# Final layer norm: the last scale-and-shift of two row tiles moved from the Vector engine to GpSimd, with the output stores reordered

A Trainium2 kernel in raw Bass, reviewed for correctness before it was run.

## The reference

~~~python
import math
import jax, jax.numpy as jnp
from jax import lax
import numpy as np
D_MODEL = 1024
BATCH = 1
SEQ = 1024
DEPTH = 1
CTX_LEN = 256
GRID_W = 64
D_MIX = D_MODEL
D_LRU = D_MIX // 2
LRU_BLOCKS = 8
LRU_BLOCK_W = D_LRU // LRU_BLOCKS
CONV_W = 4
LRU_C = 8.0
GLA_HEADS = 4
D_GLA_V = D_MIX - D_LRU
D_GLA_K = D_GLA_V // 2
GLA_DK = D_GLA_K // GLA_HEADS
GLA_DV = D_GLA_V // GLA_HEADS
GATE_RANK = 16
GATE_TAU = 16.0
GLA_CHUNK = 64
N_EXPERTS = 32
TOP_K = 4
D_EXPERT = D_MODEL
SWIGLU_LIMIT = 7.0
SWIGLU_ALPHA = 1.702
MOE_BLOCK = 128
N_MOD = 6
DEEPNORM_ALPHA = (2.0 * DEPTH) ** 0.25
DEEPNORM_BETA = (8.0 * DEPTH) ** -0.25
LN_EPS = 1e-5
RMS_EPS = 1e-6
SPLIT_SIZES = (D_LRU, D_LRU, D_GLA_K, D_GLA_K, D_GLA_V, D_GLA_V, GATE_RANK)
D_IN = sum(SPLIT_SIZES)
SPLIT_POINTS = tuple(sum(SPLIT_SIZES[:i + 1]) for i in range(len(SPLIT_SIZES) - 1))
kernel_name = "hymba_rglru_gla_moe_dit_layer"
f32 = jnp.float32
def layer_norm(x, g, b):
    xf = x.astype(f32)
    mu = xf.mean(-1, keepdims=True)
    var = jnp.square(xf - mu).mean(-1, keepdims=True)
    return ((xf - mu) * lax.rsqrt(var + LN_EPS) * g.astype(f32) + b.astype(f32)).astype(x.dtype)
def ada_mod(cvec, w, b):
    m = jax.nn.silu(cvec) @ w + b
    return jnp.split(m[..., None, :], N_MOD, axis=-1)
def modulate(x, shift, scale):
    return x * (1.0 + scale) + shift
def centred_dwconv(u, w, b):
    pad_l = CONV_W // 2
    pad_r = CONV_W - 1 - pad_l
    L = u.shape[-2]
    up = jnp.pad(u, [(0, 0)] * (u.ndim - 2) + [(pad_l, pad_r), (0, 0)])
    out = b
    for tap in range(CONV_W):
        out = out + up[..., tap:tap + L, :] * w[tap]
    return out
def to_col_major(t, rows):
    B_, L, C = t.shape
    return t.reshape(B_, rows, GRID_W, C).transpose(0, 2, 1, 3).reshape(B_, L, C)
def from_col_major(t, rows):
    B_, L, C = t.shape
    return t.reshape(B_, GRID_W, rows, C).transpose(0, 2, 1, 3).reshape(B_, L, C)
def _linear_combine(left, right):
    a_l, b_l = left
    a_r, b_r = right
    return a_l * a_r, a_r * b_l + b_r
def rglru_scan(u, h0, w_a, b_a, w_x, b_x, lam):
    B_, L, _ = u.shape
    ub = u.reshape(B_, L, LRU_BLOCKS, LRU_BLOCK_W)
    r = jax.nn.sigmoid(jnp.einsum('blnc,ncd->blnd', ub, w_a).reshape(B_, L, D_LRU) + b_a)
    i = jax.nn.sigmoid(jnp.einsum('blnc,ncd->blnd', ub, w_x).reshape(B_, L, D_LRU) + b_x)
    log_a = (-LRU_C * jax.nn.softplus(-lam.astype(f32))) * r.astype(f32)
    a = jnp.exp(log_a)
    b = jnp.sqrt(-jnp.expm1(2.0 * log_a)) * (i * u).astype(f32)
    b = b.at[:, 0].add(a[:, 0] * h0)
    _, h = lax.associative_scan(_linear_combine, (a, b), axis=1)
    return h
def gla_chunked(q, k, v, log_alpha, s0):
    B_, H, L, _ = q.shape
    n = L // GLA_CHUNK
    def chunks(t):
        return t.astype(f32).reshape(B_, H, n, GLA_CHUNK, t.shape[-1])
    qc, kc, vc, lac = chunks(q), chunks(k), chunks(v), chunks(log_alpha)
    bcum = jnp.cumsum(lac, axis=-2)
    btot = bcum[..., -1:, :]
    q_dec = qc * jnp.exp(bcum)
    k_dec = kc * jnp.exp(-bcum)
    k_end = kc * jnp.exp(btot - bcum)
    mask = jnp.tril(jnp.ones((GLA_CHUNK, GLA_CHUNK), dtype=bool))
    scores = jnp.where(mask, jnp.einsum('bhnik,bhnjk->bhnij', q_dec, k_dec), 0.0)
    o_intra = jnp.einsum('bhnij,bhnjv->bhniv', scores, vc)
    chunk_kv = jnp.einsum('bhnjk,bhnjv->bhnkv', k_end, vc)
    decay_tot = jnp.exp(btot[..., 0, :])
    def step(s, inp):
        dec, kv = inp
        return dec[..., None] * s + kv, s
    s_final, s_starts = lax.scan(step, s0, (jnp.moveaxis(decay_tot, 2, 0), jnp.moveaxis(chunk_kv, 2, 0)))
    s_starts = jnp.moveaxis(s_starts, 0, 2)
    o_inter = jnp.einsum('bhnik,bhnkv->bhniv', q_dec, s_starts)
    o = (o_intra + o_inter).reshape(B_, H, L, GLA_DV)
    return o, s_final
def mix_stream(u, rows, lru_init, gla_init, w_in, conv_w, conv_b, lru_wa, lru_ba, lru_wx, lru_bx,
               lru_lam, gla_wa, gla_ba):
    B_, L, _ = u.shape
    proj = u @ w_in
    x_lru, gate_lru, q, k, v, g, a_low = jnp.split(proj, SPLIT_POINTS, axis=-1)
    if rows is None:
        x_lru = centred_dwconv(x_lru, conv_w, conv_b)
    else:
        x_lru = centred_dwconv(x_lru.reshape(B_, rows, GRID_W, D_LRU), conv_w, conv_b).reshape(B_, L, D_LRU)
        q, k, v, a_low = (to_col_major(t, rows) for t in (q, k, v, a_low))
    def heads(t):
        return t.reshape(B_, L, GLA_HEADS, -1).transpose(0, 2, 1, 3)
    qh = heads(q) * (GLA_DK ** -0.5)
    kh = heads(k)
    vh = heads(v)
    lru_states, gla_states, h_dirs, o_dirs = [], [], [], []
    for d in range(2):
        xs = x_lru if d == 0 else jnp.flip(x_lru, 1)
        h = rglru_scan(xs, lru_init[d], lru_wa[d], lru_ba[d], lru_wx[d], lru_bx[d], lru_lam[d])
        lru_states.append(h[:, -1])
        h_dirs.append(h if d == 0 else jnp.flip(h, 1))
        la = heads(jax.nn.log_sigmoid((a_low @ gla_wa[d] + gla_ba[d]).astype(f32)) / GATE_TAU)
        seqs = (qh, kh, vh, la) if d == 0 else tuple(jnp.flip(t, 2) for t in (qh, kh, vh, la))
        o, s = gla_chunked(*seqs, gla_init[d])
        gla_states.append(s)
        o_dirs.append(o if d == 0 else jnp.flip(o, 2))
    h_lru = h_dirs[0] + h_dirs[1]
    o_gla = (o_dirs[0] + o_dirs[1]).transpose(0, 2, 1, 3).reshape(B_, L, D_GLA_V)
    if rows is not None:
        o_gla = from_col_major(o_gla, rows)
    return (h_lru, gate_lru, o_gla, g), jnp.stack(lru_states), jnp.stack(gla_states)
def merge_heads(h_lru, gate_lru, o_gla, g, gla_norm_g, w_out):
    y_lru = h_lru * jax.nn.gelu(gate_lru.astype(f32))
    B_, L, _ = o_gla.shape
    oh = o_gla.reshape(B_, L, GLA_HEADS, GLA_DV)
    oh = oh * lax.rsqrt(jnp.mean(jnp.square(oh), -1, keepdims=True) + RMS_EPS)
    y_gla = oh.reshape(B_, L, D_GLA_V) * gla_norm_g.astype(f32) * jax.nn.silu(g.astype(f32))
    y = jnp.concatenate([y_lru, y_gla], axis=-1).astype(w_out.dtype)
    return y @ w_out
def moe_ffn(h, w_router, b_router, w_gate, b_gate, w_up, b_up, w_down, b_down):
    B_, L, D = h.shape
    xt = h.reshape(-1, D)
    T = xt.shape[0]
    logits = (xt @ w_router + b_router).astype(f32)
    top_v, top_i = lax.top_k(logits, TOP_K)
    top_w = jax.nn.softmax(top_v, axis=-1)
    n_assign = T * TOP_K
    expert_flat = top_i.reshape(-1)
    token_flat = jnp.arange(n_assign, dtype=jnp.int32) // TOP_K
    w_flat = top_w.reshape(-1)
    order = jnp.argsort(expert_flat)
    e_sorted = expert_flat[order]
    counts = jnp.bincount(expert_flat, length=N_EXPERTS)
    starts = jnp.cumsum(counts) - counts
    padded = (counts + MOE_BLOCK - 1) // MOE_BLOCK * MOE_BLOCK
    pad_ends = jnp.cumsum(padded)
    pad_starts = pad_ends - padded
    rank = jnp.arange(n_assign, dtype=jnp.int32) - starts[e_sorted]
    dest = pad_starts[e_sorted] + rank
    n_blocks = -(-(n_assign + N_EXPERTS * (MOE_BLOCK - 1)) // MOE_BLOCK)
    n_rows = n_blocks * MOE_BLOCK
    row_token = jnp.zeros((n_rows,), jnp.int32).at[dest].set(token_flat[order])
    row_weight = jnp.zeros((n_rows,), f32).at[dest].set(w_flat[order])
    block_expert = jnp.minimum(
        jnp.searchsorted(pad_ends, jnp.arange(n_blocks, dtype=jnp.int32) * MOE_BLOCK, side='right'),
        N_EXPERTS - 1)
    def expert_block(args):
        tok, e = args
        xb = xt[tok]
        gate = jnp.minimum(xb @ w_gate[e] + b_gate[e], SWIGLU_LIMIT)
        up = jnp.clip(xb @ w_up[e] + b_up[e], -SWIGLU_LIMIT, SWIGLU_LIMIT)
        act = (up + 1.0) * gate * jax.nn.sigmoid(SWIGLU_ALPHA * gate)
        return act @ w_down[e] + b_down[e]
    y_rows = lax.map(expert_block, (row_token.reshape(n_blocks, MOE_BLOCK), block_expert))
    y_rows = y_rows.reshape(n_rows, D) * row_weight[:, None].astype(y_rows.dtype)
    y = jnp.zeros_like(xt).at[row_token].add(y_rows.astype(xt.dtype))
    return y.reshape(B_, L, D)
def setup_inputs(seed: int = 0) -> dict:
    key = jax.random.key(seed)
    ks = jax.random.split(key, 32)
    nrm = lambda k, shape, s: jax.random.normal(k, shape, f32) * s
    a_init = jax.random.uniform(ks[13], (DEPTH, 2, D_LRU), f32, 0.9, 0.999)
    root = a_init ** (1.0 / LRU_C)
    lru_lam = jnp.log(root) - jnp.log1p(-root)
    return {
        "x": nrm(ks[0], (BATCH, SEQ, D_MODEL), 1.0),
        "c": nrm(ks[1], (BATCH, D_MODEL), 1.0),
        "ctx": nrm(ks[2], (BATCH, CTX_LEN, D_MODEL), 1.0),
        "c_ctx": nrm(ks[3], (D_MODEL,), 1.0),
        "w_ada": nrm(ks[4], (DEPTH, D_MODEL, N_MOD * D_MODEL), 0.5 * D_MODEL ** -0.5),
        "b_ada": nrm(ks[5], (DEPTH, N_MOD * D_MODEL), 0.02),
        "w_in": nrm(ks[6], (DEPTH, D_MODEL, D_IN), D_MODEL ** -0.5),
        "conv_w": nrm(ks[7], (DEPTH, CONV_W, D_LRU), CONV_W ** -0.5),
        "conv_b": nrm(ks[8], (DEPTH, D_LRU), 0.02),
        "lru_wa": nrm(ks[9], (DEPTH, 2, LRU_BLOCKS, LRU_BLOCK_W, LRU_BLOCK_W), LRU_BLOCK_W ** -0.5),
        "lru_ba": nrm(ks[10], (DEPTH, 2, D_LRU), 0.02),
        "lru_wx": nrm(ks[11], (DEPTH, 2, LRU_BLOCKS, LRU_BLOCK_W, LRU_BLOCK_W), LRU_BLOCK_W ** -0.5),
        "lru_bx": nrm(ks[12], (DEPTH, 2, D_LRU), 0.02),
        "lru_lam": lru_lam,
        "gla_wa": nrm(ks[14], (DEPTH, 2, GATE_RANK, D_GLA_K), GATE_RANK ** -0.5),
        "gla_ba": nrm(ks[15], (DEPTH, 2, D_GLA_K), 0.1),
        "gla_norm_g": 1.0 + nrm(ks[16], (DEPTH, D_GLA_V), 0.02),
        "w_out": nrm(ks[17], (DEPTH, D_MIX, D_MODEL), DEEPNORM_BETA * D_MIX ** -0.5),
        "ln1_g": 1.0 + nrm(ks[18], (DEPTH, D_MODEL), 0.02),
        "ln1_b": nrm(ks[19], (DEPTH, D_MODEL), 0.02),
        "w_router": nrm(ks[20], (DEPTH, D_MODEL, N_EXPERTS), D_MODEL ** -0.5),
        "b_router": nrm(ks[21], (DEPTH, N_EXPERTS), 0.01),
        "w_gate": nrm(ks[22], (DEPTH, N_EXPERTS, D_MODEL, D_EXPERT), D_MODEL ** -0.5),
        "b_gate": nrm(ks[23], (DEPTH, N_EXPERTS, D_EXPERT), 0.02),
        "w_up": nrm(ks[24], (DEPTH, N_EXPERTS, D_MODEL, D_EXPERT), D_MODEL ** -0.5),
        "b_up": nrm(ks[25], (DEPTH, N_EXPERTS, D_EXPERT), 0.02),
        "w_down": nrm(ks[26], (DEPTH, N_EXPERTS, D_EXPERT, D_MODEL), DEEPNORM_BETA * D_EXPERT ** -0.5),
        "b_down": nrm(ks[27], (DEPTH, N_EXPERTS, D_MODEL), 0.02),
        "ln2_g": 1.0 + nrm(ks[28], (DEPTH, D_MODEL), 0.02),
        "ln2_b": nrm(ks[29], (DEPTH, D_MODEL), 0.02),
    }
def reference(x, c, ctx, c_ctx, w_ada, b_ada, w_in, conv_w, conv_b, lru_wa, lru_ba, lru_wx, lru_bx,
              lru_lam, gla_wa, gla_ba, gla_norm_g, w_out, ln1_g, ln1_b, w_router, b_router, w_gate,
              b_gate, w_up, b_up, w_down, b_down, ln2_g, ln2_b):
    B_ = x.shape[0]
    rows = x.shape[1] // GRID_W
    zero_lru = jnp.zeros((2, B_, D_LRU), f32)
    zero_gla = jnp.zeros((2, B_, GLA_HEADS, GLA_DK, GLA_DV), f32)
    for l in range(DEPTH):
        sh1, sc1, g1, sh2, sc2, g2 = ada_mod(c, w_ada[l], b_ada[l])
        sh1c, sc1c, g1c, sh2c, sc2c, g2c = ada_mod(c_ctx[None], w_ada[l], b_ada[l])
        mix_params = (w_in[l], conv_w[l], conv_b[l], lru_wa[l], lru_ba[l], lru_wx[l], lru_bx[l],
                      lru_lam[l], gla_wa[l], gla_ba[l])
        raw_ctx, lru_ctx_state, gla_ctx_state = mix_stream(
            modulate(ctx, sh1c, sc1c), None, zero_lru, zero_gla, *mix_params)
        raw_lat, _, _ = mix_stream(
            modulate(x, sh1, sc1), rows, lru_ctx_state, gla_ctx_state, *mix_params)
        y = merge_heads(*raw_lat, gla_norm_g[l], w_out[l])
        x = layer_norm(DEEPNORM_ALPHA * x + g1 * y, ln1_g[l], ln1_b[l])
        moe_params = (w_router[l], b_router[l], w_gate[l], b_gate[l], w_up[l], b_up[l], w_down[l], b_down[l])
        x = layer_norm(DEEPNORM_ALPHA * x + g2 * moe_ffn(modulate(x, sh2, sc2), *moe_params),
                       ln2_g[l], ln2_b[l])
        if l < DEPTH - 1:
            y_c = merge_heads(*raw_ctx, gla_norm_g[l], w_out[l])
            ctx = layer_norm(DEEPNORM_ALPHA * ctx + g1c * y_c, ln1_g[l], ln1_b[l])
            ctx = layer_norm(DEEPNORM_ALPHA * ctx + g2c * moe_ffn(modulate(ctx, sh2c, sc2c), *moe_params),
                             ln2_g[l], ln2_b[l])
    return x
_drawn_inputs = setup_inputs
def setup_inputs(seed=0):
    import zlib
    import numpy as np
    out = dict(_drawn_inputs(seed))
    spreads = {}
    factors = {'ctx': 4.037,
     'conv_b': 3.101,
     'lru_ba': 64.0,
     'lru_bx': 119.883,
     'gla_wa': 4.223,
     'gla_ba': 8.0,
     'gla_norm_g': 37.414,
     'b_router': 32.773,
     'b_gate': 31.714,
     'b_up': 43.958,
     'b_down': 8.0,
     'ln2_g': 7.34,
     'ln2_b': 21.507}
    for name, (base, spread) in spreads.items():
        noise = np.random.default_rng([zlib.crc32(name.encode()), seed]).standard_normal(out[name].shape)
        drawn = base * np.exp(spread * noise) if base else spread * noise
        out[name] = __import__('jax').numpy.asarray(drawn.astype(out[name].dtype))
    for name, factor in factors.items():
        out[name] = (out[name] * factor).astype(out[name].dtype)
    return out
~~~

## The kernel before

This version passed the check below.

Parts that the change does not touch are left out, as marked.

~~~python
import math
from contextlib import ExitStack
import concourse.bass as bass
from concourse import mybir
ALU = mybir.AluOpType
ACT = mybir.ActivationFunctionType
AX_X = mybir.AxisListType.X
F32 = mybir.dt.float32
I32 = mybir.dt.int32
U32 = mybir.dt.uint32
P = 128
BANK = 512
ds = bass.ds
class Chain:
    def __init__(self, eng, sem):
        self.eng, self.sem, self.n = eng, sem, 0
    def link(self, ins):
        self.n += 1
        ins.then_inc(self.sem, 1)
        self.eng.wait_ge(self.sem, self.n)
def layer(nc, x, c, ctx, c_ctx, w_ada, b_ada, w_in, conv_w, conv_b, lru_wa, lru_ba, lru_wx, lru_bx,
          lru_lam, gla_wa, gla_ba, gla_norm_g, w_out, ln1_g, ln1_b, w_router, b_router, w_gate,
          b_gate, w_up, b_up, w_down, b_down, ln2_g, ln2_b, out):
    SEQ, D = x.shape[1], x.shape[2]
    CTX = ctx.shape[1]
    L = SEQ + CTX
    GRID_W = 64
    ROWS = SEQ // GRID_W
    KD = D // P
    NT, NTC = SEQ // P, CTX // P
    D_LRU = conv_w.shape[2]
    JL = D_LRU // P
    DK, DV = 64, 128
    HEADS = (D - D_LRU) // DV
    PAIRS = HEADS // 2
    RANK = gla_wa.shape[2]
    CH = 64
    NCH, NCHC = SEQ // CH, CTX // CH
    NE, TOPK = w_router.shape[2], 4
    ALPHA = 2.0 ** 0.25
    LN_EPS, RMS_EPS = 1e-5, 1e-6
    LIMIT, SWIGLU = 7.0, 1.702
    HT, QR = 64, 32
    QW = D // 4
    MAXJ = NE - 1 + SEQ * TOPK // P
    OUTER, INNER = 16, 4
    assert OUTER * INNER >= MAXJ + 1
    JOBS = OUTER * INNER
    JW = JOBS + 4
    GUP, DNP = 8, 4
    NC = 8
    J_TYP, J_ORD, J_E, J_FIRST, J_LIVE, J_NJ, J_STORED, J_THREE = range(8)
    TROWS = OUTER * INNER + 4
    NOTOKEN = 1 << 20
    segs_all = [(0, 512), (512, 1024), (1024, L)]
    segs_lat = segs_all[:2]
    h2_dram = nc.dram_tensor("h2_rows", [SEQ, D], F32).ap()
    acc_dram = nc.dram_tensor("stream_rows", [SEQ, D], F32).ap()
    tab_dram = nc.dram_tensor("job_table", [P, NC], I32).ap()
    ctxs = ExitStack()
    with ctxs:
        def sb(name, shape, dt=F32):
            return ctxs.enter_context(nc.sbuf_tensor(name, shape, dt))
        def sem(name):
            return ctxs.enter_context(nc.semaphore(name))
# ... lines 66 to 77 left out
        C_C, C_CTX, C_BADA, C_CONVW, C_CONVB = 0, 8, 16, 32, 48
        C_BA, C_BX, C_LAM, C_GBA, C_GN, NPAR = 52, 60, 68, 76, 80, 84
        AW = 45056
# ... lines 81 to 94 left out
        O_YT, O_XL, O_QT, O_KT, O_V, O_AL, O_U, O_L, O_W, O_Z = (
            0, 8192, 13312, 15360, 17920, 23040, 24320, 34560, 39680, 42752)
        YT = reg(O_YT, KD, SEQ)
        XL = reg(O_XL, JL, L)
        QT = reg(O_QT, PAIRS, SEQ)
        KT = reg(O_KT, PAIRS, L)
        V = reg(O_V, NT + NTC, HEADS * DV)
        AL = reg(O_AL, L)
        wada1 = [reg(off, 2, 4 * BANK) for off in (0, 4096, O_U, O_U + 4096)]
        AS = 2 * P
# ... lines 105 to 111 left out
        WRING = 3
# ... lines 113 to 122 left out
        NSLOT = 2 + NCH
# ... lines 124 to 138 left out
        O_RT = o
        o = O_X1 + 18432
        OH = reg(o, NT, TOPK, NE); o += 1024
# ... lines 142 to 146 left out
        ixf = reg(o, NT, 8); o += 64
        ev = reg(o, NT, TOPK); o += 32
        iot = reg(o, NE); o += 32
        assert o <= AW
        o = 18432
        tmpO = reg(o, NT, TOPK, NE); o += 1024
        Gx = reg(o, NT, NE); o += 256
        rt = reg(o, 16, NE); o += 512
        pos, posi = reg(o, NT, TOPK), reg(o + 32, NT, TOPK).bitcast(I32); o += 64
        slotf, jobf = reg(o, NT, TOPK), reg(o + 32, NT, TOPK); o += 64
        loi, hii = reg(o, NT, TOPK).bitcast(I32), reg(o + 32, NT, TOPK).bitcast(I32); o += 64
        empty = reg(o, 4, JOBS); o += 4 * JOBS
        over = reg(o, NT, NE); o += 256
# ... lines 160 to 166 left out
        assert o <= 24576
        slot_is = reg(O_X1, NT, TOPK, P)
        job_is = reg(O_X1 + 4096, NT, TOPK, JOBS, 2)
        lw = lruw[:, :, :].rearrange("p a b -> p (a b)")
        topw = lw[:, 512:544].rearrange("p (t k) -> p t k", t=NT)
# ... lines 172 to 184 left out
        CW = D // 4
        tok_g = reg(O_X1 + 18432, 4, JW).bitcast(I32)
        gidx = lw[:, 1808:1812].bitcast(U32)
        slots = masks[:, 0, :].bitcast(F32)
        jobcol = masks[:, 1, 0:JOBS].bitcast(F32)
        tabc = small[:, 32:32 + NC].bitcast(I32)
        st, mv = small[:, 0:12], small[:, 12:14]
        ln_sum, ln_neg, ln_sq, ln_std, ln_r = (small[:, c:c + NT] for c in (16, 24, 40, 48, 56))
        fmask = reg(AW - P, P)
        eps_ln, eps_rms = sb("eps_ln", [P, 1]), sb("eps_rms", [P, 1])
        csil = sb("csil", [P, KD, 2])
        wa_sb = sb("wa_sb", [P, 2, 2 * P])
        decay = sb("decay", [P, 2, 2, NCH + NCHC])
        ssq, rr = par[:, C_BADA:C_BADA + 2 * NT], par[:, C_C:C_C + 2 * NT]
        ring = [reg(2048 * q, 2, D) for q in range(GUP + DNP)]
        o = O_X1 + 8192
        xg = reg(o, D); o += 1024
        xT = reg(o, KD, P); o += 1024
        gb = reg(o, D); o += 1024
        ub = reg(o, D); o += 1024
        sg = reg(o, D); o += 1024
        aT = reg(o, KD, P); o += 1024
        yb = reg(o, D); o += 1024
        ebias = reg(o, 3, D); o += 3072
        assert o <= AW
        xacc = reg(16384, 2, D)
        brow = adarow[0:1, 0:3, :].rearrange("p a b -> p (a b)")
        mod2 = ada1[:, :, :, :].rearrange("p a b c -> p (a b c)")[:, 0:2 * KD].rearrange("p (s k) -> p s k", s=2)
        fin = reg(0, NT, D)
        ln2r = reg(8192, 2, D)
        lnx = reg(10240, 2, D)
        EARLY = 4
        last_is = reg(O_X1 + 4096, EARLY, P)
        last_tok = lw[:, 620:621]
        psall = ctxs.enter_context(nc.psum_tensor("psall", [P, 8 * BANK], F32))
        ps = [psall[:, i * BANK:(i + 1) * BANK] for i in range(8)]
        psG, psU = psall[:, 0:2 * BANK], psall[:, 2 * BANK:4 * BANK]
        psT, psY = psall[:, 4 * BANK:6 * BANK], psall[:, 6 * BANK:8 * BANK]
        FULL = [(0, P, 0, 0, D)]
        HALF = [(HT * j, HT * j + HT, 0, BANK * j, BANK) for j in range(2)]
        QUARTER = [(QR * j, QR * j + QR, BANK, QW * j, QW) for j in range(4)]
        JOB_KINDS = {4: (FULL, 0, D), 3: (HALF + QUARTER, 0, BANK + QW), 2: (HALF, 0, BANK), 1: (QUARTER, BANK, BANK + QW)}
        QUARTER_AT = {1: 0, 3: HT}
        settled = sem("settled")
        var_ready, std_ready = sem("var_ready"), sem("std_ready")
        vch, ach, pch = sem("vector_chain"), sem("scalar_chain"), sem("pool_chain")
        const_ready = sem("const_ready")
        d_par, d_lruw, d_bada, d_wv = sem("d_par"), sem("d_lruw"), sem("d_bada"), sem("d_wv")
        d_wada = [sem(f"d_wada{i}") for i in range(4)]
        d_adaw, ada2_mm, arow1_out, arow1_ready, ada_summed = (
            sem("d_adaw"), sem("ada2_mm"), sem("arow1_out"), sem("arow1_ready"), sem("ada_summed"))
        d_x = [sem(f"d_x{i}") for i in range(3)]
        d_win = [sem(f"d_win{i}") for i in range(WRING)]
        par_turned, par_ready, cs_ready = sem("par_turned"), sem("par_ready"), sem("cs_ready")
        ada_used, ada1_ready, adarow_done = sem("ada_used"), sem("ada1_ready"), sem("adarow_done")
        x_turned, uT_act, uT_dve = sem("x_turned"), sem("uT_act"), sem("uT_dve")
        proj_done, proj_act, proj_dve, conv_started = sem("proj_done"), sem("proj_act"), sem("proj_dve"), sem("conv_started")
        lru_mm, lru_sig, lru_exp, lru_b2, lru_sqrt, lru_ix, lru_done, cl_ready = (
            sem("lru_mm"), sem("lru_sig"), sem("lru_exp"), sem("lru_b2"), sem("lru_sqrt"), sem("lru_ix"),
            sem("lru_done"), sem("cl_ready"))
        lru_cb, gated = sem("lru_cb"), sem("gated")
        z_mm, z_min, z_abs, z_log, cum_step, ends_in = (
            sem("z_mm"), sem("z_min"), sem("z_abs"), sem("z_log"), sem("cum_step"), sem("ends_in"))
# ... lines 248 to 260 left out
        x_scaled, x_stored = sem("x_scaled"), [sem("x_stored0"), sem("x_stored1")]
        iota_ready, top_exp_in, top_exp, tab_stored, tab_ready = (
            sem("iota_ready"), sem("top_exp_in"), sem("top_exp"), sem("tab_stored"), sem("tab_ready"))
        tab_col, moe_clear, mod_turned = sem("tab_col"), sem("moe_clear"), sem("mod_turned")
        y_biased, w_now = sem("y_biased"), sem("w_now")
        d_gu = [sem(f"d_gu{q}") for q in range(GUP)]
        d_dn = [sem(f"d_dn{q}") for q in range(DNP)]
# ... lines 268 to 275 left out
        d_fin = [sem(f"d_fin{t}") for t in range(NT)]
        d_ln2, ln2_scaled, fin_ready, fin_stored = (
            sem("d_ln2"), sem("ln2_scaled"), sem("fin_ready"), sem("fin_stored"))
        row_mid, row_sq = sem("row_mid"), sem("row_sq")
        JB = 5
        CQ, CK, CV = 2 * D_LRU, 2 * D_LRU + PAIRS * P, 2 * D_LRU + 2 * PAIRS * P
        CG = CV + HEADS * DV
        CA = CG + HEADS * DV
# ... lines 284 to 289 left out
        tiles += [("g", j, CG + j * P, P) for j in range(HEADS)]
        for n, (kind, j, c0, w) in enumerate(tiles):
            if n == JL:
                jobs += [("v", T, None, None) for T in range(NT + NTC)]
# ... lines 294 to 300 left out
        NPA, NPV = counts
        job_of = {(k, j, s): i for i, (k, j, s, _) in enumerate(jobs)}
        plan, at_job, at_ada, NADA = [("job", i) for i in range(3)], 3, 0, 16
        for lstep in range(2 * JL):
# ... lines 305 to 337 left out
        NS = NCHC + NCH
        def settle(eng):
            eng.sem_inc(settled, 1)
        KEY_GROUPS = [(0, [(0, t) for t in range(4)]), (1, [(0, t) for t in range(4, 8)]),
                      (2, [(0, 8), (0, 9), (1, 8), (1, 9)]), (3, [(1, t) for t in range(4)]),
                      (0, [(1, t) for t in range(4, 8)])]
        STATE_GROUPS = [list(range(8)), list(range(8, 16)), list(range(16, NS - 1))]
# ... lines 345 to 357 left out
        def _(sp):
# ... lines 359 to 419 left out
            sp.dma_start(xres[:, 0], x[0, 0:P, :]).then_inc(d_xres[0], 16)
            for i, v in enumerate((ln1_g, ln1_b)):
                sp.dma_start(ln1r[:, i], v.partition_broadcast(P).rearrange("p a n -> p (a n)")).then_inc(d_ln1, 16)
            sp.dma_start(wrt, w_router[0].rearrange("(k p) e -> p k e", p=P)).then_inc(d_rt, 16)
# ... lines 424 to 447 left out
            sp.wait_ge(tab_stored, 16)
            sp.dma_start(tab[0:1, :], tab_dram[0:TROWS].rearrange("a b -> (a b)").unsqueeze(0)).then_inc(tab_ready, 16)
            sp.wait_ge(tab_ready, 16)
            def dn_pieces(e, u):
# ... lines 452 to 455 left out
            def bias_rows(e):
                for g, b_v in enumerate((b_gate, b_up)):
                    sp.dma_start(brow[:, g * D:(g + 1) * D], b_v[0][ds(e, 1)]).then_inc(d_bias, 16)
            def down_row(e):
# ... lines 460 to 464 left out
            with sp.Fori(0, OUTER) as o4:
                live = sp.value_load(tab[0:1, ds(o4 * (INNER * NC) + J_LIVE, 1)], min_val=0, max_val=1)
                with sp.If(live > 0):
                    with sp.Fori(0, INNER) as i4:
                        u = o4 * INNER + i4
                        nxt = sp.value_load(tab[0:1, ds(u * NC + (2 * NC + J_FIRST), 1)], min_val=0, max_val=1)
                        with sp.If(nxt > 0):
                            e = sp.value_load(tab[0:1, ds(u * NC + (2 * NC + J_E), 1)], min_val=0, max_val=NE - 1)
                            spread = sp.value_load(tab[0:1, ds(u * NC + (NC + J_ORD), 1)], min_val=16, max_val=16 * NE)
                            sp.wait_ge(bias_spread, spread)
                            settle(sp)
                            bias_rows(e)
                            gu_pieces(e, u)
                        now = sp.value_load(tab[0:1, ds(u * NC + (NC + J_FIRST), 1)], min_val=0, max_val=1)
                        with sp.If(now > 0):
                            ed = sp.value_load(tab[0:1, ds(u * NC + (NC + J_E), 1)], min_val=0, max_val=NE - 1)
                            with sp.If(u > 0):
                                spread = sp.value_load(tab[0:1, ds(u * NC + J_ORD, 1)], min_val=16, max_val=16 * NE)
                                sp.wait_ge(bdn_spread, spread)
                                settle(sp)
                            down_row(ed)
                            dn_pieces(ed, u)
                        sp.nop()
                    sp.nop()
            njobs = sp.value_load(tab[0:1, J_NJ:J_NJ + 1], min_val=SEQ * TOPK // P, max_val=MAXJ)
            others = sp.value_load(tab[0:1, ds(njobs * NC + J_STORED, 1)], min_val=16, max_val=16 * P)
            sp.wait_ge(gu_used, njobs * GUP)
            settle(sp)
            for i, v in enumerate((ln2_g, ln2_b)):
                sp.dma_start(ln2r[:, i], v.partition_broadcast(P).rearrange("p a n -> p (a n)")).then_inc(d_ln2, 16)
            sp.wait_ge(y_stored, others)
            settle(sp)
            for t in range(EARLY):
                sp.dma_start(fin[:, t], acc_dram[t * P:(t + 1) * P, :]).then_inc(d_fin[t], 16)
            sp.wait_ge(y_stored, njobs * 16)
            settle(sp)
            for t in range(EARLY, NT):
                sp.dma_start(fin[:, t], acc_dram[t * P:(t + 1) * P, :]).then_inc(d_fin[t], 16)
            for t in range(NT):
                sp.wait_ge(fin_ready, t + 1)
                sp.dma_start(out[0, t * P:(t + 1) * P, :], fin[:, t]).then_inc(fin_stored, 16)
            sp.wait_ge(fin_stored, 16 * NT)
        def gate_up(pe, kind, u, order_, k0, k1):
            if k0 == 0:
                pe.wait_ge(xT_ready, u + 1)
                pe.wait_ge(gu_free, u + 1)
            sweeps = {4: ("full",), 3: ("half", "quarter"), 2: ("half",), 1: ("quarter",)}[kind]
            for sweep in sweeps:
                for k in range(k0, k1):
                    for g in range(2):
                        q = 2 * (k // 2) + g
                        if k % 2 == 0 and sweep == sweeps[0]:
                            pe.wait_ge(d_gu[q], order_)
                            if kind < 4:
                                settle(pe)
                        w = ring[q][:, k % 2]
                        if sweep == "full":
                            for s in range(2):
                                mm = pe.matmul(ps[2 * g + s], xT[:, k, :], w[:, s * BANK:(s + 1) * BANK],
                                               start=(k == 0), stop=(k == KD - 1))
                        if sweep == "half":
                            for j in range(2):
                                mm = pe.matmul(ps[2 * g][HT * j:HT * j + HT, :], xT[:, k, 0:HT], w[:, j * BANK:(j + 1) * BANK],
                                               start=(k == 0), stop=(k == KD - 1), skip_group_check=True)
                        if sweep == "quarter":
                            r = slice(QUARTER_AT[kind], QUARTER_AT[kind] + QR)
                            for j in range(4):
                                mm = pe.matmul(ps[2 * g + 1][QR * j:QR * j + QR, 0:QW], xT[:, k, r], w[:, j * QW:(j + 1) * QW],
                                               start=(k == 0), stop=(k == KD - 1), skip_group_check=True)
                        if k % 2 and sweep == sweeps[-1]:
                            mm.then_inc(gu_used, 1)
        def down(pe, kind, u, order_):
# ... lines 537 to 540 left out
            for sweep in sweeps:
                for k in range(KD):
                    if k % 2 == 0 and sweep == sweeps[0]:
                        pe.wait_ge(d_dn[k // 2], order_)
                        if kind < 4:
                            settle(pe)
                    w = ring[GUP + k // 2][:, k % 2]
                    if sweep == "full":
# ... lines 549 to 576 left out
        def job_row(eng, regs, row):
            eng.reg_load(regs, tab[0:1, ds(row * NC, len(regs))])
        def typ_of(eng, reg):
            return eng.snap(reg, min_val=0, max_val=4)
        def ord_of(eng, reg, bounded):
            eng.reg_alu(bounded, reg, 16, ALU.max)
            return eng.snap(bounded, min_val=16, max_val=16 * NE)
        def turn(pe, src, n, first=0):
            for k in range(first, n):
# ... lines 586 to 904 left out
        def _(act):
# ... lines 906 to 934 left out
            def decays(pr, d):
                n = 2 * pr + d
                act.wait_ge(cum_step, 8 if pr else 2 * n + 2)
                act.activation(gQ[pr][:, d], gBC[d][:, 0:SEQ], ACT.Exp, scale=1.0 / 16).then_inc(eq_act, 1)
                act.activation(gK[pr][:, d], gBC[d][:, 0:SEQ], ACT.Exp, scale=-1.0 / 16).then_inc(eq_act, 1)
                act.wait_ge(ends_in, 2 * n + 2)
                act.activation(gLA[:, d], gLA[:, d], ACT.Exp, scale=1.0 / 16).then_inc(ends_exp, 1)
# ... lines 942 to 1109 left out
            def row_std(T):
                act.wait_ge(row_sq, T)
                act.activation(ln_std[:, T:T + 1], ln_sq[:, T:T + 1], ACT.Sqrt, scale=1.0 / D, bias=eps_ln[:, :]).then_inc(std_ready, 1)
            row_total(1)
            act.wait_ge(var_ready, NT + 1)
            act.activation(ln_std[:, 0:1], mv[:, 1:2], ACT.Sqrt, bias=eps_ln[:, :]).then_inc(std_ready, 1)
            row_mean(1)
            for T in range(1, NT):
# ... lines 1118 to 1124 left out
        def _(dve):
# ... lines 1126 to 1171 left out
            def cumulate(pr, d):
# ... lines 1173 to 1189 left out
                dve.tensor_copy(decay[:, pr, d].unsqueeze(2), btot).then_inc(ends_in, 1)
                dve.tensor_tensor(ke3, btot.to_broadcast([P, NS, CH]), bc3, ALU.subtract).then_inc(ends_in, 1)
            def decayed(pr, d):
                n = 2 * pr + d
                dve.wait_ge(eq_act, 2 * n + 1)
                dve.tensor_tensor(gQ[pr][:, d], gQ[pr][:, d], QT[:, pr], ALU.mult)
                dve.wait_ge(eq_act, 2 * n + 2)
                dve.tensor_tensor(gK[pr][:, d], gK[pr][:, d], KT[:, pr, 0:SEQ], ALU.mult).then_inc(qk_decayed, 1)
                dve.wait_ge(ends_exp, 2 * n + 1)
                dve.tensor_tensor(gLA[:, d], gLA[:, d], KT[:, pr], ALU.mult).then_inc(qk_decayed, 1)
            nconv = 0
            for what, i in plan:
# ... lines 1202 to 1236 left out
                elif what == "scan":
# ... lines 1238 to 1250 left out
                    else:
                        link(dve.tensor_tensor_scan(arena_rev(lT, SEQ), arena_rev(lA, SEQ), arena_rev(lC, SEQ), last,
                                                    ALU.mult, ALU.add))
                        dve.tensor_tensor(lH[:, j], lH[:, j], lT[:, 0:SEQ], ALU.add).then_inc(lru_done, 1)
                        dve.wait_ge(lru_done, i + 1)
                if what != "job":
# ... lines 1257 to 1324 left out
            def invert(pr):
                dve.wait_ge(rms_root, pr + 1)
                if pr:
                    dve.wait_ge(on_act, NT)
                dve.reciprocal(rr[:, :], ssq[:, :]).then_inc(rr_ready, 1)
            def gate_outputs(pr):
                for T in range(NT):
                    dve.wait_ge(on_turned, NT * pr + 4 * (T // 4) + 4)
                    for h in range(2):
                        H = 2 * pr + h
# ... lines 1335 to 1399 left out
            for t in range(NT):
                yv = ybuf[:, t % 2]
                if t == 1:
                    dve.wait_ge(iota_ready, 3)
                    link(dve.tensor_copy(iot, ioti2))
                    link(dve.tensor_copy(slots, iota_i))
# ... lines 1406 to 1438 left out
            select(NT - 1)
            dve.tensor_tensor(ev, mx8[:, :, 0:TOPK], mx8[:, :, 0:1].to_broadcast([P, NT, TOPK]), ALU.subtract).then_inc(top_exp_in, 1)
            def weigh(u, kind, order_):
                parts, lo, hi = JOB_KINDS[kind]
# ... lines 1443 to 1445 left out
                if kind in (1, 3):
                    mm = dve.tensor_copy(wcolq, row_w[:, 2 if kind == 1 else 3, ds(u, 1)])
                mm.then_inc(w_now, 1)
                dve.wait_ge(dn_used, u * DNP + DNP)
                dve.wait_ge(bdn_spread, order_)
# ... lines 1451 to 1453 left out
                mm.then_inc(y_biased, 1)
                dve.wait_ge(w_now, u + 1)
                dve.wait_ge(y_biased, u + 2)
                for p0, p1, c, b, n in parts:
# ... lines 1458 to 1495 left out
            dve.wait_ge(list_mm, NT)
            dve.tensor_tensor(first4, ps[0][:, 0:TOPK], quarter_of, ALU.mult).then_inc(list_ready, 1)
            link(dve.tensor_scalar(r(CNT)[:, 0:1], r(CNT)[:, 0:1], 1.0, None, ALU.max))
            link(dve.tensor_scalar(ri(T0), r(CNT), float(QR - 1), None, ALU.add))
# ... lines 1500 to 1514 left out
            U = small[:, 16:32]
# ... lines 1516 to 1546 left out
            dve.nop().then_inc(y_biased, 2)
            dve.nop().then_inc(w_now, 1)
            dve.nop().then_inc(gu_free, 1)
            pad_of = r(PAD).unsqueeze(1).to_broadcast([P, NT, NE])
# ... lines 1551 to 1571 left out
            for T in range(0, NT, 2):
                Ts = slice(T, T + 2)
                dve.tensor_tensor(slot_is[:, Ts], slots.unsqueeze(1).unsqueeze(1).to_broadcast([P, 2, TOPK, P]),
                                  slotf[:, Ts].unsqueeze(3).to_broadcast([P, 2, TOPK, P]), ALU.is_equal)
                link(dve.tensor_tensor(job_is[:, Ts, :, :, 1], jobcol.unsqueeze(1).unsqueeze(1).to_broadcast([P, 2, TOPK, JOBS]),
                                       jobf[:, Ts].unsqueeze(3).to_broadcast([P, 2, TOPK, JOBS]), ALU.is_equal))
                link(dve.tensor_tensor(job_is[:, Ts, :, :, 0], job_is[:, Ts, :, :, 1],
                                       id1[:, Ts].unsqueeze(3).to_broadcast([P, 2, TOPK, JOBS]), ALU.mult))
                link(dve.tensor_tensor(job_is[:, Ts, :, :, 1], job_is[:, Ts, :, :, 1],
                                       topw[:, Ts].unsqueeze(3).to_broadcast([P, 2, TOPK, JOBS]), ALU.mult))
                dve.nop().then_inc(list_in, 2)
            dve.wait_ge(list_mm, NT + 2)
# ... lines 1584 to 1616 left out
            with dve.Fori(0, OUTER) as o4:
                with dve.If(typ_of(dve, typ_p) + typ_of(dve, typ_c) > 0):
                    with dve.Fori(0, INNER) as i4:
                        u = o4 * INNER + i4
                        with dve.If(typ_of(dve, typ_p) + typ_of(dve, typ_c) > 0):
# ... lines 1622 to 1626 left out
                            with dve.If(typ_of(dve, typ_n) > 0):
                                dve.reg_alu(rows_n, typ_n, 16, ALU.mult)
                                dve.reg_alu(rows_in, rows_in, rows_n, ALU.add)
                                dve.reg_alu(wait_n, rows_in, 64, ALU.max)
                                rows_due = dve.snap(wait_n, min_val=64, max_val=64 * JOBS)
                                dve.wait_ge(xg_ready, rows_due)
                                settle(dve)
                                dve.wait_ge(gu_used, u * GUP + GUP)
                                settle(dve)
                                turn_rows_in()
                            order_ = ord_of(dve, ord_c, wait_c)
                            by_kind(dve, typ_of(dve, typ_c), lambda kind: swiglu(u, kind))
                            with dve.If(tp > 0):
                                orderp = ord_of(dve, ord_p, wait_p)
                                with dve.If(typ_of(dve, typ_c) < 1):
                                    link(dve.tensor_copy(last_tok, tok_f[:, 0, ds(u, 1)]))
                                    for T in range(EARLY):
                                        link(dve.tensor_scalar(last_is[:, T, :], slots, float(P * T), last_tok, ALU.add, ALU.is_equal))
                                by_kind(dve, tp, lambda kind: weigh(u, kind, orderp))
                                dve.nop()
                            for to, of in ((typ_p, typ_c), (ord_p, ord_c), (typ_c, typ_n), (ord_c, ord_n)):
                                dve.reg_mov(to, of)
                        dve.nop()
                    dve.nop()
            dve.wait_ge(d_ln2, 32)
            dve.wait_ge(half_mm, 3)
            for s in range(2):
                link(dve.bn_stats(st[:, 6 * s:6 * s + 6], total(0)[:, s * BANK:(s + 1) * BANK]))
            link(dve.bn_aggr(mv, st))
            dve.nop().then_inc(var_ready, 1)
            for T in range(NT):
                if T:
                    dve.wait_ge(row_sq, T)
                dve.scalar_tensor_tensor(out=fin[:, T], in0=total(T), scalar=ln_neg[:, T:T + 1] if T else mv[:, 0:1],
                                         in1=ln2r[:, 0], op0=ALU.add if T else ALU.subtract, op1=ALU.mult).then_inc(ln2_scaled, 1)
                dve.wait_ge(std_ready, NT + T + 1)
                link(dve.reciprocal(ln_r[:, T:T + 1], ln_std[:, T:T + 1]))
                dve.wait_ge(ln2_scaled, T + 1)
                dve.scalar_tensor_tensor(out=fin[:, T], in0=fin[:, T], scalar=ln_r[:, T:T + 1], in1=ln2r[:, 1],
                                         op0=ALU.mult, op1=ALU.add).then_inc(fin_ready, 1)
        @block.gpsimd
        def _(pool):
            ch = Chain(pool, pch)
            link = ch.link
            link(pool.memset(ident[:, :], 0.0))
            pool.affine_select(out=ident[:, :], in_=ident[:, :], compare_op=ALU.not_equal, fill=1.0, base=0,
                               pattern=[[-1, P]], channel_multiplier=1).then_inc(const_ready, 1)
            link(pool.memset(wa_sb[:, :, :], 0.0))
            pool.memset(lruw[:, :, :], 0.0).then_inc(const_ready, 1)
            link(pool.memset(ones[:, :], 1.0))
            link(pool.memset(eps_ln[:, :], LN_EPS))
            link(pool.memset(eps_rms[:, :], RMS_EPS))
            link(pool.affine_select(out=tri[:, :], in_=ones[:, :], compare_op=ALU.is_gt, fill=0.0, base=0,
                                    pattern=[[1, P]], channel_multiplier=-1))
            mf = fmask
            for d in range(2):
                sgn = 1 - 2 * d
                link(pool.affine_select(out=mf, in_=ones[:, :], compare_op=ALU.is_ge, fill=0.0, base=0,
                                        pattern=[[sgn, P]], channel_multiplier=-sgn))
                if d == 0:
                    link(pool.memset(mf[0:CH, CH:P], 0.0))
                else:
                    link(pool.memset(mf[CH:P, 0:CH], 0.0))
                link(pool.tensor_copy(masks[:, d, :], mf))
            pool.nop().then_inc(const_ready, 1)
            for i in range(2 * JL):
                pool.wait_ge(lru_sig, 6 * i + 6)
                pool.tensor_tensor(lC, lC, XL[:, i // 2], ALU.mult).then_inc(lru_ix, 1)
            pool.wait_ge(adarow_done, NADA + 1)
            for t in range(NT):
                pool.wait_ge(x1_ready, t + 1)
                if t == 0:
                    pool.iota(tokid, pattern=[[P, NT], [0, TOPK]], base=0, channel_multiplier=1).then_inc(iota_ready, 1)
                    pool.iota(ioti2, pattern=[[1, NE]], base=0, channel_multiplier=0).then_inc(iota_ready, 1)
                    link(pool.iota(tok1, pattern=[[0, 1]], base=0, channel_multiplier=1))
                    pool.iota(iota_i, pattern=[[1, P]], base=0, channel_multiplier=0).then_inc(iota_ready, 1)
                if t >= 2:
                    pool.wait_ge(h2_stored[t % 2], 16 * (t // 2))
# ... lines 1705 to 1710 left out
            def gather(col, n, kind):
                pool.tensor_copy(gidx.bitcast(I32).unsqueeze(2), tok_g[:, :, col]).then_inc(gidx_ready, 1)
                pool.wait_ge(gidx_ready, n)
                settle(pool)
                rows_in(kind)
            def rows_in(kind):
# ... lines 1717 to 1720 left out
            def scatter(u, kind):
# ... lines 1722 to 1726 left out
                pool.wait_ge(sidx_ready, u + 1)
                settle(pool)
                def add_rows(index, cols, n):
                    to = acc_dram.rearrange("a (j n) -> (a j) n", j=n) if n > 1 else acc_dram
                    return pool.indirect_dma_start(out=to, out_offset=bass.IndirectOffsetOnAxis(ap=index, axis=0),
                                                   in_=yb[:, cols], in_offset=None, bounds_check=n * SEQ - 1,
                                                   oob_is_err=False, compute_op=ALU.add)
                if kind == 4:
                    add_rows(sidx, slice(0, D), 1).then_inc(y_stored, 16)
                if kind == 3:
                    done = pool.value_load(tab[0:1, ds(u * NC + J_THREE, 1)], min_val=16, max_val=16 * NE)
                    add_rows(sidxq, slice(BANK, BANK + QW), 4).then_inc(yq_stored, 16)
                    pool.wait_ge(yq_stored, done)
                    settle(pool)
                if kind in (2, 3):
                    add_rows(sidx, slice(0, BANK), 2).then_inc(y_stored, 16)
# ... lines 1743 to 1753 left out
            pool.wait_ge(moe_clear, 2)
            t2 = pool.value_load(tab[0:1, 2 * NC + J_TYP:2 * NC + J_TYP + 1], min_val=0, max_val=4)
            by_kind(pool, t2, lambda kind: gather(slice(2, 3), 2, kind))
            def spread_rows():
# ... lines 1758 to 1764 left out
            with pool.Fori(0, OUTER) as o4:
                live = pool.value_load(tab[0:1, ds(o4 * (INNER * NC) + J_LIVE, 1)], min_val=0, max_val=1)
                with pool.If(live > 0):
                    with pool.Fori(0, INNER) as i4:
                        u = o4 * INNER + i4
                        t2 = pool.value_load(tab[0:1, ds(u * NC + (3 * NC + J_TYP), 1)], min_val=0, max_val=4)
                        with pool.If(t2 > 0):
                            pool.wait_ge(xT_ready, u + 2)
                            settle(pool)
                            by_kind(pool, t2, lambda kind: gather(ds(u + 3, 1), u + 3, kind))
                            pool.nop()
                        tp = pool.value_load(tab[0:1, ds(u * NC + J_TYP, 1)], min_val=0, max_val=4)
                        with pool.If(tp > 0):
                            with pool.If(u > 1):
                                stored = pool.value_load(tab[0:1, ds(u * NC + J_STORED, 1)], min_val=16, max_val=16 * P)
                                pool.wait_ge(y_stored, stored)
                                settle(pool)
                            pool.nop().then_inc(yb_free, 1)
                        nxt = pool.value_load(tab[0:1, ds(u * NC + (2 * NC + J_FIRST), 1)], min_val=0, max_val=1)
                        with pool.If(nxt > 0):
                            ordn = pool.value_load(tab[0:1, ds(u * NC + (2 * NC + J_ORD), 1)], min_val=16, max_val=16 * NE)
                            pool.wait_ge(gu_free, u + 2)
                            settle(pool)
                            pool.wait_ge(d_bias, ordn * 2)
                            settle(pool)
                            spread_rows()
                        with pool.If(tp > 0):
                            pool.wait_ge(y_dve, u + 2)
                            settle(pool)
                            tc = pool.value_load(tab[0:1, ds(u * NC + (NC + J_TYP), 1)], min_val=0, max_val=4)
                            with pool.If(tc < 1):
                                for T in range(EARLY):
                                    pool.wait_ge(d_fin[T], 16)
                            by_kind(pool, tp, lambda kind: scatter(u, kind))
                            pool.nop()
                        now = pool.value_load(tab[0:1, ds(u * NC + (NC + J_FIRST), 1)], min_val=0, max_val=1)
                        with pool.If(now > 0):
                            ordc = pool.value_load(tab[0:1, ds(u * NC + (NC + J_ORD), 1)], min_val=16, max_val=16 * NE)
                            pool.wait_ge(y_biased, u + 2)
                            settle(pool)
                            pool.wait_ge(d_bdn, ordc)
                            settle(pool)
                            spread_down()
                        pool.nop()
                    pool.nop()
_INS = ['x', 'c', 'ctx', 'c_ctx', 'w_ada', 'b_ada', 'w_in', 'conv_w', 'conv_b', 'lru_wa', 'lru_ba', 'lru_wx', 'lru_bx',
        'lru_lam', 'gla_wa', 'gla_ba', 'gla_norm_g', 'w_out', 'ln1_g', 'ln1_b', 'w_router', 'b_router', 'w_gate',
        'b_gate', 'w_up', 'b_up', 'w_down', 'b_down', 'ln2_g', 'ln2_b']
def kernel(**inputs):
    import numpy as _np
    import concourse.bacc as _bacc
    from concourse import mybir as _mybir
    from concourse.bass_utils import run_bass_kernel_spmd as _run
    nc = _bacc.Bacc("TRN2", target_bir_lowering=False, num_devices=1)
    arrays, args = {}, []
    for name in _INS:
        a = _np.ascontiguousarray(inputs[name])
        arrays[f"in_{name}_dram"] = a
        args.append(nc.dram_tensor(f"in_{name}_dram", a.shape, _mybir.dt.from_np(a.dtype), kind="ExternalInput").ap())
    args.append(nc.dram_tensor("out_dram", inputs["x"].shape, _mybir.dt.float32, kind="ExternalOutput").ap())
    layer(nc, *args)
    r = _run(nc, [arrays], core_ids=[0])
    return r.results[0]["out_dram"]
~~~

## The change

The tail of the kernel normalises eight row tiles on the Vector engine and stores them. This version gives the closing step of tiles 1 and 4, times 1/std plus `ln2_b`, to the otherwise idle GpSimd engine, so that the Vector engine can go straight on to the next tile. It reuses `w_now` and `iota_ready` for the handoffs and stores the tiles in the order in which they are expected to finish.

~~~diff
--- before.py
+++ after.py
@@ -213,8 +213,9 @@
         fin = reg(0, NT, D)
         ln2r = reg(8192, 2, D)
         lnx = reg(10240, 2, D)
         EARLY = 4
+        BY_POOL = (1, 4)
         last_is = reg(O_X1 + 4096, EARLY, P)
         last_tok = lw[:, 620:621]
         psall = ctxs.enter_context(nc.psum_tensor("psall", [P, 8 * BANK], F32))
         ps = [psall[:, i * BANK:(i + 1) * BANK] for i in range(8)]
@@ -499,10 +500,13 @@
             sp.wait_ge(y_stored, njobs * 16)
             settle(sp)
             for t in range(EARLY, NT):
                 sp.dma_start(fin[:, t], acc_dram[t * P:(t + 1) * P, :]).then_inc(d_fin[t], 16)
-            for t in range(NT):
-                sp.wait_ge(fin_ready, t + 1)
+            for t in (0, 2, 1, 3, 5, 4, 6, 7):
+                if t in BY_POOL:
+                    sp.wait_ge(iota_ready, 4 + BY_POOL.index(t))
+                else:
+                    sp.wait_ge(fin_ready, t + 1 - len([p for p in BY_POOL if p < t]))
                 sp.dma_start(out[0, t * P:(t + 1) * P, :], fin[:, t]).then_inc(fin_stored, 16)
             sp.wait_ge(fin_stored, 16 * NT)
         def gate_up(pe, kind, u, order_, k0, k1):
             if k0 == 0:
@@ -1659,8 +1663,11 @@
                     dve.wait_ge(row_sq, T)
                 dve.scalar_tensor_tensor(out=fin[:, T], in0=total(T), scalar=ln_neg[:, T:T + 1] if T else mv[:, 0:1],
                                          in1=ln2r[:, 0], op0=ALU.add if T else ALU.subtract, op1=ALU.mult).then_inc(ln2_scaled, 1)
                 dve.wait_ge(std_ready, NT + T + 1)
+                if T in BY_POOL:
+                    dve.reciprocal(ln_r[:, T:T + 1], ln_std[:, T:T + 1]).then_inc(w_now, 1)
+                    continue
                 link(dve.reciprocal(ln_r[:, T:T + 1], ln_std[:, T:T + 1]))
                 dve.wait_ge(ln2_scaled, T + 1)
                 dve.scalar_tensor_tensor(out=fin[:, T], in0=fin[:, T], scalar=ln_r[:, T:T + 1], in1=ln2r[:, 1],
                                          op0=ALU.mult, op1=ALU.add).then_inc(fin_ready, 1)
@@ -1806,8 +1813,16 @@
                             settle(pool)
                             spread_down()
                         pool.nop()
                     pool.nop()
+            last_job = pool.value_load(tab[0:1, J_NJ:J_NJ + 1], min_val=SEQ * TOPK // P, max_val=MAXJ)
+            for i, T in enumerate(BY_POOL):
+                pool.wait_ge(ln2_scaled, T + 1)
+                pool.wait_ge(w_now, last_job + (2 + i))
+                settle(pool)
+                pool.tensor_tensor(out=fin[:, T], in0=fin[:, T], in1=ln_r[:, T:T + 1].to_broadcast([P, D]), op=ALU.mult)
+                settle(pool)
+                pool.tensor_tensor(out=fin[:, T], in0=fin[:, T], in1=ln2r[:, 1], op=ALU.add).then_inc(iota_ready, 1)
 _INS = ['x', 'c', 'ctx', 'c_ctx', 'w_ada', 'b_ada', 'w_in', 'conv_w', 'conv_b', 'lru_wa', 'lru_ba', 'lru_wx', 'lru_bx',
         'lru_lam', 'gla_wa', 'gla_ba', 'gla_norm_g', 'w_out', 'ln1_g', 'ln1_b', 'w_router', 'b_router', 'w_gate',
         'b_gate', 'w_up', 'b_up', 'w_down', 'b_down', 'ln2_g', 'ln2_b']
 def kernel(**inputs):
~~~

## The check

The check is the build for the chip, then a run in the instruction-level simulator with its race detector on. The run must end, and the outputs must be finite and agree with the reference within bounds. The ways it can end:

A. it passes
B. a data race: two accesses to the same memory (SBUF, PSUM or DRAM) that nothing orders, a PSUM bank conflict among them
C. a semaphore race: a wait that different increments can meet, or an increment or clear that is not ordered with a wait and can change what the wait sees
D. deadlock or hang: instructions wait on each other for ever, whether the build finds the cycle, the simulator stops, or the run times out
E. NaN or inf turns up in an output or on the way
F. wrong values: finite, but they differ from the reference by more than the check allows
G. a read of memory that was never written or still holds another tile's data, or an access out of bounds
H. the build refuses the kernel: no space, an operand or instruction that the hardware rules do not allow, or a check of the builder such as low-precision accumulation
I. the chip stops the program with an error

## The review, before the run

**Vector to GpSimd handoff.** Pool reads `fin[:, T]`, `ln_r[:, T]` and `ln2r[:, 1]`.
- `fin[:, T]` is covered by `pool.wait_ge(ln2_scaled, T + 1)`. The DVE increments once per tile, so tile 1 gives 2 and tile 4 gives 5. Safe.
- `ln_r` is covered by `w_now`. One opening `nop` gives 1, and `weigh` adds one per job. Its own wait `u + 1` confirms that u runs from 1 to njobs, which leaves njobs + 1. The two new reciprocals give njobs + 2 and njobs + 3, which match `last_job + (2 + i)`. Safe.
- `ln2r` is ordered through the DVE's `dve.wait_ge(d_ln2, 32)`, which precedes the `ln2_scaled` increments. Safe.

**Store counts.** `fin_ready` now counts tiles 0, 2, 3, 5, 6, 7. The SP waits are 1, 2, 3, 4, 5, 6, since `t + 1` loses one for each Pool tile below t. Safe.

`iota_ready` was 3 after setup, and its visible DVE wait is for 3, long past. The Pool adds raise it to 4 and 5, which SP expects for tiles 1 and 4. Both increments come from one engine in program order. The kernel already accepts consecutive same-engine increments, as ACT does on `eq_act`. `fin_stored` still reaches 128.

**Deadlock.** Pool leaves its loop after issuing the last scatter. SP needs that scatter's `y_stored` to load the remaining tiles, and the DVE needs nothing further from Pool. SP waits for tile 1 after tile 2 and for tile 4 after tile 5. The DVE does not wait for SP's stores. No cycle.

**Operands.** Pool touches SBUF only. `fin[:, T]` is [P, D], and the [P, 1] reciprocal is broadcast with step zero. `last_job` comes from the same `tab` that Pool reads throughout its loop. `fin`, `ln2r` and `lnx` do not overlap (0, 8192, 10240). The DVE writes other columns of `ln_r` and other tiles of `fin` meanwhile.

**Numerics.** The fused multiply and add becomes two fp32 operations, which is negligible here.

**The doubtful place: the two Pool instructions themselves.** The first writes `fin[:, T]` with `op=ALU.mult`. The second reads and overwrites the same 1024 columns with `op=ALU.add`. Between them stands only `settle(pool)`, which is `eng.sem_inc(settled, 1)`. That increments a semaphore from the sequencer; it waits for nothing. The multiply has no `then_inc`, so no semaphore records its completion before the add is issued. The Trainium skill's PSUM page says that a sequencer instruction waits for earlier work to be dispatched, not completed.

Every other visible `settle` follows a `wait_ge`; this one follows none. Elsewhere the kernel waits for same-engine results:
- `link(pool.memset(ident...))` comes before the in-place `affine_select`.
- Each `mf` step on Pool is linked.
- `gather` uses `gidx_ready` and waits for it.
- The DVE path being replaced has `dve.wait_ge(ln2_scaled, T + 1)` before its in-place second step.

The counterargument is that each GpSimd core serves the same 16 partitions in both instructions. The Trainium skill's GPSIMD page warns only about partitions written by a different core, so silicon may well produce the right values. A detector that derives order from semaphores would still report a read after write and a write after write on `fin[:, 1]`. The remedy is `link(...)` around the multiply.

This pair deserves the least trust. If the detector accepts Pool program order on matching partitions, nothing else here looks wrong.

Chances: A 28%, B 59%, C 5%, D 3%, E 1%, F 1%, G 1%, H 1%, I 1%.

Forecast: B

## The result

The version failed with a data race.

~~~text
RaceCondition: Single-core race (core 0)
READ(arena) without proper synchronization with prior op WRITE(arena) which is Pool instruction #420, but this READ is only synchronized with Pool instructions through #417.
Prior Instruction I-6714 :  PL TensorTensor out=[dt.float32@arena_set+1024:[[45056, 128], [1, 1024]]] in=[dt.float32@arena_set+1024:[[45056, 128], [1, 1024]], dt.float32@small_set+57:[[64, 128], [0, 1024]]] op=AluOpType.mult 
Current Instruction I-6716 :  PL TensorTensor out=[dt.float32@arena_set+1024:[[45056, 128], [1, 1024]]] in=[dt.float32@arena_set+1024:[[45056, 128], [1, 1024]], dt.float32@arena_set+9216:[[45056, 128], [1, 1024]]] op=AluOpType.add  update:S[iota_ready]++1
~~~

## The repair

A later version passed the same check. Against the failing version:

~~~diff
--- before.py
+++ after.py
@@ -1813,20 +1813,19 @@
                             settle(pool)
                             spread_down()
                         pool.nop()
                     pool.nop()
             last_job = pool.value_load(tab[0:1, J_NJ:J_NJ + 1], min_val=SEQ * TOPK // P, max_val=MAXJ)
             for i, T in enumerate(BY_POOL):
                 pool.wait_ge(ln2_scaled, T + 1)
                 pool.wait_ge(w_now, last_job + (2 + i))
                 settle(pool)
-                pool.tensor_tensor(out=fin[:, T], in0=fin[:, T], in1=ln_r[:, T:T + 1].to_broadcast([P, D]), op=ALU.mult)
-                settle(pool)
+                link(pool.tensor_tensor(out=fin[:, T], in0=fin[:, T], in1=ln_r[:, T:T + 1].to_broadcast([P, D]), op=ALU.mult))
                 pool.tensor_tensor(out=fin[:, T], in0=fin[:, T], in1=ln2r[:, 1], op=ALU.add).then_inc(iota_ready, 1)
 _INS = ['x', 'c', 'ctx', 'c_ctx', 'w_ada', 'b_ada', 'w_in', 'conv_w', 'conv_b', 'lru_wa', 'lru_ba', 'lru_wx', 'lru_bx',
         'lru_lam', 'gla_wa', 'gla_ba', 'gla_norm_g', 'w_out', 'ln1_g', 'ln1_b', 'w_router', 'b_router', 'w_gate',
         'b_gate', 'w_up', 'b_up', 'w_down', 'b_down', 'ln2_g', 'ln2_b']
 def kernel(**inputs):
     import numpy as _np
     import concourse.bacc as _bacc
     from concourse import mybir as _mybir
     from concourse.bass_utils import run_bass_kernel_spmd as _run
~~~

## Why

**The cause.** In the new tail of the Pool program, two instructions work in place on the same tile:

`pool.tensor_tensor(out=fin[:, T], in0=fin[:, T], in1=ln_r[:, T:T + 1].to_broadcast([P, D]), op=ALU.mult)`

and, after a `settle(pool)`, the one with `in1=ln2r[:, 1], op=ALU.add`. The add reads what the multiply writes. The multiply carries no `then_inc`, so no semaphore marks its completion before the add is issued. The `settle(pool)` between them is only `eng.sem_inc(settled, 1)`: an increment with no wait. It cannot hold the add back until the multiply's output has landed.

**How the message comes about.** The addresses identify the trip.
- `fin = reg(0, NT, D)` with D = 1024 puts tile 1 at column 1024, and the message shows `arena_set+1024`.
- `ln_r` starts at column 56 of `small`, and the message shows `small_set+57`, which is T = 1.
- `ln2r = reg(8192, 2, D)` puts its second row at 9216, and the message shows `arena_set+9216`.

This is therefore the first trip, `BY_POOL[0]`. The prior instruction is the multiply and the current one is the add with `iota_ready++`. The detector numbers the multiply #420 and finds the add synchronised with Pool instructions only through #417. Program order on Pool did not count as synchronisation for this read after write.

Which instruction is #417 cannot be told from the message. The waits on `ln2_scaled` and `w_now` precede the multiply and depend on Vector increments, so they could not cover it.

The second trip, tile 4, has the same pair of lines. The reported failure stops at tile 1, so a report for tile 4 is not shown.

**The repair.** It wraps the multiply in `link(...)`. `Chain.link` does `ins.then_inc(self.sem, 1)` and then `self.eng.wait_ge(self.sem, self.n)`. The completion of the multiply now raises `pool_chain`, and Pool waits for that count before the add is issued. `Chain.n` is counted while the program is being written. The `for i, T in enumerate(BY_POOL)` loop is a Python loop, so each trip gets its own count.

This supplies real order between write and read. It is a cure, and it does not merely silence the check.

The repair also drops the second `settle(pool)`. That line ordered nothing here, so its removal is tidying. Removing it alone was not run, and neither was adding `link` while keeping it.

Everything else in the change stayed as it was and passed with the repair: the store order, the reused `w_now` and `iota_ready` counts, the `ln2_scaled` waits and the first `settle(pool)`. None of these caused the failure.

**Not settled.** Whether and why the version needs a `settle` after its waits elsewhere is not shown by these runs. The message names only the read. The overwrite of the same columns by the add is equally unordered by the code, but no report shows it.

## On a chip

Nothing shown proves harm on a chip. The Trainium skill's GPSIMD page names stale reads when a Pool instruction reads partitions that a different core wrote in the preceding one, and here each core reads back only its own 16 partitions. Whether a core's own writes have always landed before its next instruction reads them is not stated, so relying on it would rest on nothing shown.

## The review in hindsight

The review forecast B and named the exact pair. The deciding step was to open the helper: "`settle(pool)`, which is `eng.sem_inc(settled, 1)`", together with "The multiply has no `then_inc`, so no semaphore records its completion." From those two facts it follows that no wait ahead of the add can cover the multiply.

Comparing the pair with the linked Pool instructions and with the replaced Vector path, which has `dve.wait_ge(ln2_scaled, T + 1)` before its in-place second step, showed what was missing. Its proposed remedy, `link(...)` around the multiply, is what the later version did. It also kept the chip question apart from the detector question, which the result does not contradict.

## What to carry to other kernels

When a fused instruction is split into two in-place steps, or a step moves to another engine, check that a wait or an explicit drain that covers the first step stands before the second, even if both run on one engine. Read the body of any helper that stands between them: a bare semaphore increment without a wait does not hold the next instruction back until the earlier one has completed. If the replaced code had a wait between dependent steps, look for its counterpart in the new code.
